# A change to a kernel

A Trainium2 kernel in raw Bass. Each change is traced through the code before it is run; then its result is given, and at the end why.

## The inputs

From the reference program:

~~~python
D_MODEL = 1024
BATCH = 1
SEQ = 256
DEPTH = 2
GRID_W = 64
CTX_LEN = 256
N_MIXERS = 4
Q_BLOCK = 128
ROPE_BASE = 10000.0
EPS = 1e-6
ADA_CHUNKS = 6
RET_HEADS = 4
RET_DK = D_MODEL // RET_HEADS
RET_DV = 2 * RET_DK
RET_CHUNK = 128
DIFF_HEADS = 8
DIFF_DH = D_MODEL // (2 * DIFF_HEADS)
DIFF_DV = 2 * DIFF_DH
NA_HEADS = 16
NA_DH = D_MODEL // NA_HEADS
NA_WIN_H = 8
NA_WIN_W = 16
MLA_HEADS = 16
MLA_Q_RANK = 256
MLA_KV_RANK = 128
MLA_NOPE = 64
MLA_ROPE = 32
MLA_V = 64
MLA_QK = MLA_NOPE + MLA_ROPE
FFN_HIDDEN = -(-8 * D_MODEL // (3 * 256)) * 256
CHUNK = 64
D_FF = 4096
LN_EPS = 1e-5
NORM_EPS = 1e-6
H_A = 4
DK_A = 128
DV_A = 128
CONV_K = 4
A_QK = H_A * DK_A
A_V = H_A * DV_A
H_B = 4
D_B = 128
B_PREV = 8
REL_CLIP = 128
B_W = H_B * D_B
H_C = 8
HKV_C = 2
G_C = H_C // HKV_C
D_C = 64
WINDOW = 128
C_PREV = WINDOW // CHUNK
C_Q = H_C * D_C
C_KV = HKV_C * D_C
N_BRANCH = 3
IN_SPLITS = (A_QK, A_QK, A_V, H_A, H_A, A_V, B_W, B_W, B_W, C_Q, C_KV, C_KV)
D_IN = sum(IN_SPLITS)
def setup_inputs(seed=0):
    out = dict(first_inputs(seed))
    for name, value in second_inputs(seed + 1).items():
        if name != "x":
            out[name + "_2"] = value
    return out
def setup_inputs(seed=0):
    import zlib
    import numpy as np
    out = dict(_drawn_inputs(seed))
    spreads = {}
    factors = {'ret_norm_g': 8.0,
     'diff_q_norm_g': 8.0,
     'diff_k_norm_g': 8.0,
     'diff_lambda': 8.0,
     'diff_subln_g': 25.116,
     'b_in_2': 8.0,
     'a_log_2': 4.779,
     'gdn_norm_g_2': 44.279,
     'rel_bias_2': 29.55,
     'sinks_2': 30.62,
     'b_gate_2': 8.0}
    for name, (base, spread) in spreads.items():
        noise = np.random.default_rng([zlib.crc32(name.encode()), seed]).standard_normal(out[name].shape)
        drawn = base * np.exp(spread * noise) if base else spread * noise
        out[name] = jnp.asarray(drawn.astype(out[name].dtype))
    for name, factor in factors.items():
        out[name] = (out[name] * factor).astype(out[name].dtype)
    return out
~~~

## The kernel

This version passes the check below. Parts that the changes do not touch are left out, as marked.

~~~python
import math
from contextlib import ExitStack
import numpy as np
import concourse.bass as bass
from concourse import mybir
F32 = mybir.dt.float32
F32R = mybir.dt.float32r
ALU = mybir.AluOpType
ACT = mybir.ActivationFunctionType
AX = mybir.AxisListType.X
P = 128
D = 1024
DC = D // P
T = 256
TT = 2 * T
CTX, LAT = slice(0, T), slice(T, TT)
EPS = 1e-6
LN_EPS = 1e-5
RET_H, RET_VB = 4, 4
# ... lines 20 to 25 left out
RAW, SPLIT = 4, 2
# ... lines 27 to 42 left out
    for name, tiles, groups in phases:
# ... lines 44 to 55 left out
def build(nc, ws, xt, col1, row1, col2, row2, relb, cst, ret_cst, ret_dist, c64, crow, aw, out):
    KB = 1024
    base = -(-nc.sbuf_base // 64) * 64
    def at(name, shape, kb, dtype=F32):
# ... lines 60 to 64 left out
    h_hi = at("h_hi", [P, DC, TT], 64, F32R)
    h_lo = at("h_lo", [P, DC, TT], 80, F32R)
# ... lines 67 to 73 left out
    ident, ones, ones64, rot_ret, rot_diff, swap64 = (cs[:, i, :] for i in range(6))
# ... lines 75 to 94 left out
    QK = at("QK", [P, 16, TT], AR)
    V = at("V", [P, RET_H, 4, TT], AR + 32)
    DM = at("DM", [P, RET_H, 4, T], AR + 64)
    rope_r = at("rope_r", [P, 2, 2, T], AR + 80)
    dist = at("dist", [P, 4, 4, T], AR + 32)
    expd = at("expd", [P, 2, 4, T], AR + 48)
    rtmp = at("rtmp", [P, 2, 2, T], AR + 84)
    att = at("att", [P, 2, 6, T], AR + 84)
    nrm = at("nrm", [P, 2, TT], AR + 96)
# ... lines 104 to 178 left out
    with ExitStack() as ctx:
        ps = ctx.enter_context(nc.psum_tensor("ps", [P, 8, 512], F32))
# ... lines 181 to 187 left out
        (mean_ready, sq_ready, square_sum, std_ready, scaled, normed, lgam_exp, lgam_one,
         lgam_ln, decays_exp, decays_ready, lgam_ready) = map(sem, (
            "mean_ready", "sq_ready", "square_sum", "std_ready", "scaled", "normed",
            "lgam_exp", "lgam_one", "lgam_ln", "decays_exp", "decays_ready", "lgam_ready"))
        (rot_ready, rot_taken, att_ready, att_decayed, ho_ready, ho_var, ho_std, ho_normed, ho_turned, ho_copied,
         ada_taken) = map(sem, (
            "rot_ready", "rot_taken", "att_ready", "att_decayed", "ho_ready", "ho_var", "ho_std", "ho_normed",
            "ho_turned", "ho_copied", "ada_taken"))
# ... lines 196 to 225 left out
        (logit_in, dist_in, lam_in, band_in, mod_scaled, lgam_abs, za_ready, centred) = map(sem, (
            "logit_in", "dist_in", "lam_in", "band_in", "mod_scaled", "lgam_abs", "za_ready",
            "centred"))
        block = ctx.enter_context(nc.Block())
        def tiles(phase, layer, eng, body, first=0, count=None, per=4):
            n0, _, total = PH[phase]
            count = total - first if count is None else count
            turns = count // per
            done = 0
            if turns > 1:
                with eng.Fori(0, turns) as i:
                    for u in range(per):
                        body(i, u, n0 + first + u, i * (per // 4) + layer * (NL // 4))
# ... lines 239 to 250 stand in the diff
            return 2 if r < 12 else r % 2
        def query_cols(q):
            return slice(T + q * P, T + q * P + P) if q < 2 else slice((q - 2) * P, (q - 1) * P)
        def group(phase, layer, g):
            return layer * GL + g + PH[phase][1]
        def raw_slot(s):
# ... lines 257 to 266 left out
        def _(sp):
# ... lines 268 to 277 left out
            sp.dma_start(out, X[:, :, LAT]).then_inc(out_done, 16)
            sp.wait_ge(out_done, 16)
        @block.gpsimd
        def _(pool):
            pool.dma_start(cs[:], cst[:, 0:768].rearrange("p (a b) -> p a b", b=P)).then_inc(consts_in, 16)
            pool.dma_start(lgam[:], row1[:, 0:8]).then_inc(logit_in, 16)
            pool.wait_ge(tile_used, ADA_FIRST - 1 + SPLIT)
# ... lines 285 to 296 stand in the diff
            pool.dma_start(lamv[:], row1[:, 8:264].rearrange("p (a b) -> p a b", b=64)).then_inc(lam_in, 16)
            pool.wait_ge(sums_taken, group("ffn_out1", 0, 2) + 2)
            pool.dma_start(bandB[:], cst[:, 1280:1792].rearrange("p (a b) -> p a b", b=T)).then_inc(band_in, 16)
            pool.dma_start(bandC[:], cst[:, 1792:2304].rearrange("p (a b) -> p a b", b=T)).then_inc(band_in, 16)
            pool.dma_start(m64[:], c64[:, 0:10 * CH].rearrange("p (a b) -> p a b", b=CH)).then_inc(band_in, 16)
            pool.dma_start(mk[:], c64[:, 10 * CH:10 * CH + 2 * P].rearrange("p (a b) -> p a b", b=P)
# ... lines 303 to 317 left out
        def _(pe):
# ... lines 319 to 331 left out
            def wide(phase, layer, rhs_hi, rhs_lo, width, first=0, count=None, ring=False, blocks=None, early=None):
                if width == T and not ring:
                    pe.wait_ge(sums_taken, group(phase, layer, first + 2))
                    pass_wait()
                def body(i, u, s, turn):
                    wait_tile(s, turn)
                    ahead = 1 if width == TT else -1
                    pe.wait_ge(sums_taken, group(phase, layer, i * 4 + first + u + ahead))
                    b = pair(phase, first + u) if width == TT else bank(phase, first + u)
                    o = [ps[:, b + mi, 0:TT] if width == TT else ps[:, b, mi * T:(mi + 1) * T] for mi in range(2)]
                    if blocks is not None and first + u == 0:
                        for c in range(DC):
                            pe.wait_ge(block_ready, blocks + c + 1)
                            pass_wait()
                            for mi in range(2):
                                ins = product(o[mi], mi * DC + c, s, rhs_hi[:, c, :], rhs_lo[:, c, :],
                                              c == 0 and (mi == 0 or width == TT),
                                              c == DC - 1 and (mi == 1 or width == TT))
                    else:
                        for mi in range(2):
                            if mi and early is not None:
                                early(first + u)
                            for c in range(DC):
                                ins = product(o[mi], mi * DC + c, s, rhs_hi[:, c, :], rhs_lo[:, c, :], c == 0, c == DC - 1)
                    ins.then_inc(tile_used, 1)
                tiles(phase, layer, pe, body, first, count, per=4 if early is None else 16)
            def values(phase, layer, x_hi, x_lo, nblk, first, count, after=None):
                def body(i, u, s, turn):
                    wait_tile(s, turn)
                    pe.wait_ge(sums_taken, group(phase, layer, i * 4 + first + u + (1 if nblk == 4 else -1)))
                    b = pair(phase, first + u) if nblk == 4 else bank(phase, first + u)
                    for kb in range(nblk):
                        o = ps[:, b + kb // 2, (kb % 2) * T:(kb % 2 + 1) * T].rearrange("p (a b) -> p a b", b=P)
                        for c in range(DC):
                            tok = slice(kb * P, kb * P + P)
                            ins = product_rows(o, slice(c, 16, DC), s, x_hi[:, c, tok], x_lo[:, c, tok],
                                               c == 0, c == DC - 1)
                    ins.then_inc(tile_used, 1)
                    if after is not None:
                        after(u)
                tiles(phase, layer, pe, body, first, count, per=4 if after is None else 16)
            def deep(phase, layer, rhs_hi, rhs_lo, width, parts, complete, early=None):
                def body(i, u, s, turn):
                    wait_tile(s, turn)
                    q = u % parts
                    if q == 0:
                        pe.wait_ge(sums_taken, group(phase, layer, u // parts + 1))
                    if u == parts - 1:
                        pe.wait_ge(operand_ready, complete)
                        pass_wait()
                    b = pair(phase, u // parts)
                    for mi in range(2):
                        if mi and early is not None:
                            early(u)
                        for c in range(DC):
                            ins = product(ps[:, b + mi, 0:width], mi * DC + c, s, rhs_hi[:, q * DC + c, :],
                                          rhs_lo[:, q * DC + c, :], q == 0 and c == 0, q == parts - 1 and c == DC - 1)
                    ins.then_inc(tile_used, 1)
                tiles(phase, layer, pe, body, per=4 * parts)
            def ffn_out(phase, cols, number, after=None):
                width = cols.stop - cols.start
                pe.wait_ge(sums_taken, group(phase, 0, 2))
                def body(first):
                    def run(i, u, s, turn):
                        wait_tile(s, turn)
                        for ci in range(2):
                            blk = bass.ds(i * 8 + 2 * (u + first) + ci, 1)
                            for m in range(DC):
                                ins = product(ps[:, m, 0:width], ci * DC + m, s, hid_hi[:, blk, cols], hid_lo[:, blk, cols],
                                              first == 0 and ci == 0, False)
                        ins.then_inc(tile_used, 1)
                    return run
                def last(i, u, s, turn):
                    wait_tile(s, turn)
                    for m in range(DC):
# ... lines 407 to 410 left out
                        if after is not None and m >= 3:
                            after(m - 3)
                tiles(phase, 0, pe, body(0), 0, 1)
                tiles(phase, 0, pe, body(1), 1, 8)
                tiles(phase, 0, pe, body(9), 9, 1)
                tiles(phase, 0, pe, last, 10, 1)
# ... lines 417 to 432 left out
            def x_block(c):
                return X[:, c, LAT]
# ... lines 435 to 438 left out
            def layer_norm(q, phase, layer, start=True):
                added_squares(q, T, SQ_LAT, q - 1)
                pe.wait_ge(sums_taken, group(phase, layer, 4) + 2)
                pass_wait()
                block_sums(x_block, (6, 7), start=start).then_inc(mean_ready, 1)
                squares(q, LAT, range(6, DC), SQ_LAT)
# ... lines 445 to 482 left out
            ada_turn(ADA_FIRST - 1, 7)
            pe.wait_ge(mod_ready, ADA_FIRST)
            wide("ret_qkv", 0, h_hi, h_lo, TT, 0, 4, blocks=0)
            pe.wait_ge(operand_ready, 1)
            wide("ret_qkv", 0, h_hi, h_lo, TT, 4, 4)
# ... lines 488 to 503 stand in the diff
                        ins = mm(ps[:, 4 + kb // 2, (kb % 2) * T:(kb % 2 + 1) * T],
                                 QK[:, 8 + 2 * h + c, own * P:own * P + P], QK[:, 2 * h + c, cols],
# ... lines 506 to 539 stand in the diff
            wide("ffn_in0", 0, h_hi, h_lo, TT, 0, 4, blocks=DC)
            pe.wait_ge(operand_ready, 3)
            wide("ffn_in0", 0, h_hi, h_lo, TT, 4)
            pe.wait_ge(operand_ready, 4)
            ffn_out("ffn_out0", slice(0, TT), 0, lambda c: squares(2, slice(0, TT), [c], SQ, 0))
            squares(2, slice(0, TT), range(5, DC), SQ, 0)
            def projection():
                for u in range(20):
# ... lines 548 to 551 left out
                    pe.wait_ge(sums_taken, group("diff_in", 0, u) + 1)
                    b = u % 2
                    if u == 0:
                        for c in range(DC):
                            pe.wait_ge(block_ready, 2 * DC + c + 1)
                            for mi in range(2):
                                ins = product(ps[:, b, mi * T:(mi + 1) * T], mi * DC + c, s, h_hi[:, c, LAT],
                                              h_lo[:, c, LAT], c == 0 and mi == 0, c == DC - 1 and mi == 1)
# ... lines 560 to 562 left out
                    elif k == 0:
                        for mi in range(2):
                            for c in range(DC):
                                ins = product(ps[:, b, mi * T:(mi + 1) * T], mi * DC + c, s, h_hi[:, c, LAT],
                                              h_lo[:, c, LAT], c == 0, c == DC - 1)
# ... lines 568 to 570 left out
                    elif k < 3:
                        if u == 1:
                            pe.wait_ge(operand_ready, 5)
                        for c in range(DC):
                            ins = product(ps[:, b, :], (k - 1) * DC + c, s, h_hi[:, c, :], h_lo[:, c, :],
# ... lines 576 to 579 left out
                    else:
                        for kb in (2 * (k - 3), 2 * (k - 3) + 1):
                            o = ps[:, b, (kb % 2) * T:(kb % 2 + 1) * T].rearrange("p (a b) -> p a b", b=P)
                            for c in range(DC):
                                tok = slice(kb * P, kb * P + P)
                                ins = product_rows(o, slice(c, 16, DC), s, h_hi[:, c, tok], h_lo[:, c, tok],
                                                   c == 0, c == DC - 1)
                                if c == DC - 1 and kb % 2:
# ... lines 588 to 593 left out
            def diff_scores(r):
# ... lines 595 to 597 left out
                elif r > 13:
                    pe.wait_ge(s_exp, r - 1)
                elif r:
# ... lines 601 to 609 left out
            def diff_turn(r):
# ... lines 611 to 613 left out
                elif 12 <= r < 14:
                    pe.wait_ge(sums_taken, group("diff_in", 0, 20) + 2)
                elif r >= 14:
                    pe.wait_ge(s_copied, r - 1)
                for kb in range(4):
                    ins = nc.tensor.transpose(ps[:, turn_bank(r), kb * P:kb * P + P], P1[:, r % 2, kb * P:kb * P + P], ident)
                ins.then_inc(s_turned, 1)
            def diff_values(h):
# ... lines 622 to 626 left out
                for kb in range(4):
                    ins = mm(ps[:, 3, 0:T], V1[:, kb, h * P:h * P + P], PT1[:, h % 2, kb, :],
                             start=kb == 0, stop=kb == 3)
# ... lines 630 to 633 left out
            def qk_sum(w, k):
# ... lines 635 to 637 left out
                elif k == 1 and w:
                    pe.wait_ge(drot_taken, 2 * w - 1)
                elif k == 2:
# ... lines 641 to 647 left out
            def turned_key(w):
                pe.wait_ge(qk_ready, 2 * w + 2)
                pe.wait_ge(qk_sums_taken, 3 * w + 3)
                mm(ps[:, 6, :].rearrange("p (a b) -> p a b", b=T), rot_diff, QK1[:, 4 + 2 * w:6 + 2 * w, LAT],
# ... lines 652 to 710 left out
            with pe.Fori(0, LAYERS2) as layer:
# ... lines 712 to 726 left out
                def key_value(i, u, s, turn):
                    wait_tile(s, turn)
                    pe.wait_ge(sums_taken, group("w_in", layer, 15))
# ... lines 730 to 739 left out
                def rates(i, u, s, turn):
                    wait_tile(s, turn)
                    pe.wait_ge(sums_taken, group("w_in", layer, 16))
# ... lines 743 to 755 left out
                def weights():
                    turn = layer * (NL // 4)
                    for k in range(12):
                        s = PH["w_gate"][0] + k
                        b = low_bank("w_gate", k)
                        for j in range(2 * DC):
                            if j == 0:
                                wait_tile(s, turn)
                                pe.wait_ge(sums_taken, group("w_gate", layer, k + (1 if k else 2)))
# ... lines 765 to 770 left out
                    for u in range(4):
                        s = PH["w_br"][0] + u
                        br = u // 2 + 1
                        for j in range(16):
                            if j == 0:
                                wait_tile(s, turn)
                            if j % 8 == 0:
                                pe.wait_ge(sums_taken, group("w_br", layer, 2 * u + j // 8 + 1))
# ... lines 779 to 958 left out
                def branch(i, u, s, turn):
                    wait_tile(s, turn)
                    for half in range(2):
                        g = 2 * (u + 4) + half
                        pe.wait_ge(sums_taken, group("w_br", layer, g + 1))
# ... lines 964 to 970 left out
                tiles("w_br", layer, pe, branch, 4, 2)
                have(4)
                def mixer_sums(u):
                    if u == 2:
                        centre(layer * 3 + 5)
                    elif u == 3:
                        pe.wait_ge(sums_taken, group("w_out", layer, 3) + 2)
                        pass_wait()
                        block_sums(x_block, (4, 5), stop=False)
                wide("w_out", layer, m_hi, m_lo, T, early=mixer_sums)
                layer_norm(layer * 3 + 5, "w_out", layer, False)
                wide("ff2_in", layer, l_hi, l_lo, T, 0, 4, blocks=layer * 3 * DC + 6 * DC)
                have(5)
                wide("ff2_in", layer, l_hi, l_lo, T, 4, ring=True)
# ... lines 985 to 987 left out
        def _(act):
            fn = nc.scalar.activation
            def split_hi(s, turn):
                act.wait_ge(raw_full[raw_slot(s)], turn * 16 + 16 * (s // 4 + 1))
                act.wait_ge(tile_used, turn * 4 + s + 1)
                nc.scalar.copy(w_hi[:, s % SPLIT], raw[:, raw_slot(s)]).then_inc(hi_done, 1)
            def only_split(phase, layer, first=0, count=None, per=4):
                tiles(phase, layer, act, lambda i, u, s, turn: split_hi(s + SPLIT, turn), first, count, per)
# ... lines 996 to 1010 left out
            def scales(q, cols, gains, hi, sq=None):
                for c in range(DC):
                    act.wait_ge(scaled, q * DC + c + 1)
                    v = X[:, c, cols] if sq is None else sq[:, c, 0:cols.stop - cols.start]
                    for part, (gain, shift) in gains(c):
                        fn(v[:, part], v[:, part], ACT.Identity, bias=shift, scale=gain)
# ... lines 1017 to 1023 left out
            def layer_norm(q, phase, layer, gains):
                s, turn = PH[phase][0] + PH[phase][2] - 1 + SPLIT, layer * (NL // 4)
                next_hi(q, s, turn, 0)
                act.wait_ge(sums_taken, group(phase, layer, 4) + 2)
                squares(q, LAT, range(6, DC), SQ_LAT)
# ... lines 1029 to 1033 left out
                scales(q, LAT, gains, l_hi)
            def ada_gains(layer, which, parts):
                def of(c):
                    return [(part, (mod[:, layer, 8 * (which + 1) + c, j:j + 1], mod[:, layer, 8 * which + c, j:j + 1]))
                            for part, j in parts]
# ... lines 1039 to 1044 left out
            def swiglu(phase, layer, dst, width, number):
                def body(i, u, s, turn):
                    if width == T:
                        split_hi(s + SPLIT, turn)
                    b = pair(phase, u) if width == TT else bank(phase, u)
                    act.wait_ge(tile_used, turn * 4 + s + 1 + SPLIT)
                    act.wait_ge(sums_taken, group(phase, layer, i * 4 + u + 1))
                    fn(dst[:, u % 2, 0:width], ps[:, b, 0:width], ACT.Silu).then_inc(silu_ready, 1)
                    if width == TT:
                        split_hi(s + SPLIT, turn)
                        next_aT((FFN_IN_ADA + FFN_OUT_ADA)[u + 1])
                tiles(phase, layer, act, body, per=4 if width == T else 32)
            both = [(CTX, 0), (LAT, 1)]
# ... lines 1058 to 1081 left out
            for c in range(DC):
                act.wait_ge(scaled, c + 1)
                for part, (gain, shift) in ada_gains(0, 0, both)(c):
                    ins = fn(SQ[:, c, part], SQ[:, c, part], ACT.Identity, bias=shift, scale=gain)
                if c % 2:
                    ins.then_inc(shifted, 1)
                else:
                    act.drain()
                    nc.scalar.copy(h_hi[:, c, :], SQ[:, c, :]).then_inc(normed, 2)
# ... lines 1091 to 1093 left out
            def next_aT(many):
                for _ in range(many):
                    n = next(aT_count)
                    if n >= 2:
                        act.wait_ge(aT_used, n - 1)
                    act.dma_start(aT[:, n % 2], aw[n]).then_inc(aT_full[n % 2], 16)
            act.wait_ge(c_rows_in, 16)
            fn(c_rows[:], c_rows[:], ACT.Silu).then_inc(c_rows_ready, 1)
            logs_and_exps()
            next_aT(2)
            act.wait_ge(lgam_abs, 1)
            fn(small[:, 0:8], small[:, 0:8], ACT.Exp).then_inc(lgam_exp, 1)
            act.wait_ge(lgam_one, 1)
            fn(small[:, 8:16], rr[:, 0:8], ACT.Ln).then_inc(lgam_ln, 1)
            def ret_decays(i, u, s, turn):
                split_hi(s + SPLIT, turn)
                next_aT(RET_QKV_ADA[u + 1] if u else 0)
                h = u // 2
                if u == 1:
                    act.wait_ge(lgam_ready, 1)
                    act.wait_ge(dist_in, 16)
                if u % 2 == 1:
                    if h:
                        act.wait_ge(decays_ready, h)
                    for d in range(2):
                        fn(expd[:, d], dist[:, d], ACT.Exp, scale=lgam[:, 4 * d + h:4 * d + h + 1]
                           ).then_inc(decays_exp, 1)
            tiles("ret_qkv", 0, act, ret_decays, 0, 2 * RET_H, per=2 * RET_H)
            only_split("ret_qkv", 0, 2 * RET_H)
            logs_and_exps()
            def head_copy(j):
# ... lines 1125 to 1131 stand in the diff
                    rstd = softx[:, j % 2, 8:9]
                    fn(rstd, softx[:, j % 2, 7:8], ACT.Ln, bias=eps_col[:, 0:1])
                    act.drain()
                    fn(rstd, rstd, ACT.Exp, scale=-0.5).then_inc(ho_std, 1)
                if j >= 2:
                    head_copy(j - 2)
            next_aT(RET_G_ADA[0])
            def gate_silu(i, u, s, turn):
                b = pair("ret_g", u)
                act.wait_ge(tile_used, turn * 4 + s + 1 + SPLIT)
                act.wait_ge(sums_taken, group("ret_g", 0, i * 4 + u + 2))
                fn(gs[:], ps[:, b:b + 2, :], ACT.Silu).then_inc(silu_ready, 1)
                split_hi(s + SPLIT, turn)
                next_aT((RET_G_ADA + RET_OUT_ADA)[u + 1])
            tiles("ret_g", 0, act, gate_silu, per=16)
            logs_and_exps()
            def split_ada(phase, plan):
                def body(i, u, s, turn):
                    split_hi(s + SPLIT, turn)
                    next_aT(plan[u + 1])
                return body
            tiles("ret_out", 0, act, split_ada("ret_out", RET_OUT_ADA), 0, 6, per=16)
            act.wait_ge(sums_taken, group("ret_out", 0, 3) + 2)
            squares(1, slice(0, TT), range(6), SQ_RET)
            only_split("ret_out", 0, 6, 1)
            last = PH["ret_out"][0] + 7 + SPLIT
            next_hi(1, last, 0, 0)
            act.wait_ge(sums_taken, group("ret_out", 0, 4) + 2)
            squares(1, slice(0, TT), range(6, DC), SQ_RET)
            next_hi(1, last, 0, 1)
            rms_root(1, TT)
            act.wait_ge(mod_scaled, 2)
            scales(1, slice(0, TT), ada_gains(0, 3, both), h_hi, SQ_RET)
            next_aT(FFN_IN_ADA[0])
            swiglu("ffn_in0", 0, fs, TT, 8)
            logs_and_exps()
            tiles("ffn_out0", 0, act, split_ada("ffn_out0", FFN_OUT_ADA), 0, 10, per=16)
# ... lines 1169 to 1176 left out
            scales(2, slice(0, TT), ada_gains(1, 0, both), h_hi, SQ)
            logs_and_exps()
            def qk_square(w, k):
                act.wait_ge(sums_taken, group("diff_in", 0, 5 * w + k + 1) + 2)
# ... lines 1181 to 1205 left out
            def diff_split(n):
                split_hi(PH["diff_in"][0] + n, 0)
# ... lines 1208 to 1251 left out
            only_split("diff_out", 0, 0, 3)
            act.wait_ge(sums_taken, group("diff_out", 0, 3) + 2)
            squares(3, LAT, range(6), SQ_LAT)
            last = PH["diff_out"][0] + 3 + SPLIT
            next_hi(3, last, 0, 0)
            act.wait_ge(sums_taken, group("diff_out", 0, 4) + 2)
            squares(3, LAT, range(6, DC), SQ_LAT)
# ... lines 1259 to 1261 left out
            scales(3, LAT, ada_gains(1, 3, [(slice(0, T), 1)]), h_hi[:, :, LAT], SQ_LAT)
            swiglu("ffn_in1", 0, fs, T, 30)
            only_split("ffn_out1", 0, 0, 10)
            for c in range(DC):
                act.wait_ge(x_ready, DC + c + 1)
                nc.scalar.copy(l_hi[:, c, :], X[:, c, LAT]).then_inc(first_hi, 1)
            only_split("ffn_out1", 0, 10, 1)
            with act.Fori(0, LAYERS2) as layer:
                swiglu("ff1_in", layer, gs2, T, 52)
                def ff_out(phase, n):
                    q = layer * 3 + n
                    logs_and_exps()
                    only_split(phase, layer, 0, 13)
                    act.wait_ge(centred, q - 3)
                    squares(q, LAT, range(6), SQ_LAT)
                    only_split(phase, layer, 13, 2)
# ... lines 1278 to 1280 left out
                def in_split(i, u, s, turn):
# ... lines 1282 to 1286 left out
                    else:
                        split_hi(s + SPLIT, turn)
# ... lines 1289 to 1291 left out
                    elif u == 13:
# ... lines 1293 to 1296 left out
                    elif u == 16:
# ... lines 1298 to 1304 left out
                def gate_out(k, function):
# ... lines 1306 to 1308 left out
                    act.wait_ge(sums_taken, group("w_gate", layer, k + 2))
# ... lines 1310 to 1376 left out
                act.wait_ge(sums_taken, group("w_out", layer, 3) + 2)
# ... lines 1378 to 1383 left out
        def _(dve):
            tt, ts, stt, copy = (nc.vector.tensor_tensor, nc.vector.tensor_scalar, nc.vector.scalar_tensor_tensor,
# ... lines 1386 to 1391 left out
            def ada_halves(many):
                for _ in range(many):
# ... lines 1394 to 1402 left out
                    if n % 16 == 15:
# ... lines 1404 to 1408 left out
                        if (l, b) in ((0, 47), (1, 15), (1, 47)):
                            scale = mod[:, l, b - 15:b - 7, :] if b == 47 else mod[:, l, b - 7:b + 1, :]
                            ts(scale, scale, 1.0, None, ALU.add).then_inc(mod_scaled, 1)
            def each(phase, layer, take, first=0, count=None, per=4, split_first=False, ada=None):
                def body(i, u, s, turn):
                    if split_first:
                        split_lo(s + SPLIT, turn)
                    dve.wait_ge(tile_used, turn * 4 + s + 1 + SPLIT)
                    take(i, u)
                    if not split_first:
                        split_lo(s + SPLIT, turn)
                    if ada is not None:
                        ada_halves(ada[u])
                tiles(phase, layer, dve, body, first, count, per if ada is None else 32)
# ... lines 1423 to 1436 left out
            def lo_part(q, c, lo, hi, v):
                dve.wait_ge(normed, q * DC + c + 1)
                tt(lo[:, c, :], v, hi[:, c, :].bitcast(F32), ALU.subtract).then_inc(block_ready, 1)
# ... lines 1440 to 1456 left out
            def add_blocks(known):
                ins = tt(SQ_LAT[:, 6:8, :], X[:, 0:2, LAT], X[:, 2:4, LAT], ALU.add)
                if known == 6:
                    dve.drain()
                    ins = tt(SQ_LAT[:, 6:8, :], SQ_LAT[:, 6:8, :], X[:, 4:6, LAT], ALU.add)
                ins.then_inc(x_added, 1)
            def centre(q, known):
                dve.wait_ge(mean_ready, 2 * q - 7)
                ts(rr[:, 0:T], ps[:, 4, 0:T], 1.0 / (known * P), None, ALU.mult)
                dve.drain()
                tt(X[:, :, LAT], X[:, :, LAT], rr[:, 0:T].unsqueeze(1).to_broadcast([P, DC, T]), ALU.subtract
                   ).then_inc(centred, 1)
                dve.drain()
            def layer_norm(q, phase, layer):
# ... lines 1471 to 1474 left out
                ts(off, ps[:, 4, 0:T], 1.0 / D, None, ALU.mult)
# ... lines 1476 to 1479 left out
                stt(dev, ps[:, 5, 0:T], 1.0 / D, dev, ALU.mult, ALU.subtract).then_inc(ln_var, 1)
                def less(c):
                    tt(X[:, c, LAT], X[:, c, LAT], off, ALU.subtract)
# ... lines 1483 to 1486 left out
                for c in range(DC + 2):
                    if c < DC:
                        if c:
                            dve.drain()
                        tt(X[:, c, LAT], X[:, c, LAT], dev, ALU.mult).then_inc(scaled, 1)
                    if c + 2 < DC:
                        less(c + 2)
                    if c >= 2:
                        lo_part(q, c - 2, l_lo, l_hi, X[:, c - 2, LAT])
                    if c == 5:
                        dve.wait_ge(hi_done, turn * 4 + s + 1)
                        tt(w_lo[:, raw_slot(s), 8:16], raw[:, raw_slot(s), 8:16],
                           w_hi[:, s % SPLIT, 8:16].bitcast(F32), ALU.subtract).then_inc(lo_done, 1)
                dve.drain()
                copy(small[:, 15:16], small[:, 14:15]).then_inc(operand_ready, 1)
            def swiglu(phase, layer, gates, prods, hi, lo, width, number, ada=None):
# ... lines 1503 to 1511 left out
                each(phase, layer, take, split_first=width == T, ada=ada)
# ... lines 1513 to 1525 left out
            tt(parts_sum[:], ident[0:4, 0:2], ident[0:4, 2:4], ALU.add).then_inc(tables_ready, 1)
# ... lines 1527 to 1534 left out
            def one_more(*chunks):
                dve.drain()
                for l, w in chunks:
                    ins = ts(mod[:, l, 8 * w:8 * w + 8, :], mod[:, l, 8 * w:8 * w + 8, :], 1.0, None, ALU.add)
                ins.then_inc(mod_scaled, 1)
            def ada_lo(t, count):
                dve.wait_ge(hi_done, t + 1)
                tt(w_lo[:, raw_slot(t)], raw[:, raw_slot(t)], w_hi[:, t % SPLIT].bitcast(F32), ALU.subtract
# ... lines 1543 to 1545 left out
            def first_parts(c):
                if c % 2:
                    dve.wait_ge(shifted, c // 2 + 1)
                    copy(h_hi[:, c, :], SQ[:, c, :])
# ... lines 1550 to 1552 left out
                tt(h_lo[:, c, :], SQ[:, c, :], h_hi[:, c, :].bitcast(F32), ALU.subtract).then_inc(block_ready, 1)
            for t in range(ADA_FIRST):
# ... lines 1555 to 1557 left out
                elif t == 6:
# ... lines 1559 to 1565 left out
                elif t == 4:
                    one_more((0, 1))
                elif t == 6:
# ... lines 1569 to 1590 left out
            ts(rr[:, 0:8], small[:, 0:8], 1.0, None, ALU.add).then_inc(lgam_one, 1)
            dve.wait_ge(lgam_ln, 1)
            ts(rr[:, 8:16], rr[:, 0:8], -1.0, 1e-30, ALU.add, ALU.max)
            dve.drain()
            nc.vector.reciprocal(rr[:, 8:16], rr[:, 8:16])
            dve.drain()
            tt(rr[:, 8:16], rr[:, 8:16], small[:, 0:8], ALU.mult)
            dve.drain()
            tt(small[:, 8:16], small[:, 8:16], rr[:, 8:16], ALU.mult)
            dve.drain()
            stt(lgam[:], lgam[:], 0.0, small[:, 8:16], ALU.min, ALU.subtract).then_inc(lgam_ready, 1)
# ... lines 1602 to 1647 stand in the diff
                for mi in range(2):
                    blk = i * 8 + 2 * u + mi
                    own = i * 4 + 2 * (u // 2) + 8 * (u % 2) + mi
                    stt(gp[:, mi:mi + 1, :], QK[:, bass.ds(own, 1), :], cols1[:, bass.ds(blk + C_RETG, 1)],
                        gs[:, mi:mi + 1, :], ALU.mult, ALU.mult)
                dve.drain()
                two = bass.ds(i * 4 + 2 * (u // 2) + 8 * (u % 2), 2)
                halves(y_hi[:, two, :], y_lo[:, two, :], gp[:]).then_inc(sums_taken, 1)
            each("ret_g", 0, take_g, ada=RET_G_ADA)
            dve.drain()
            copy(small[:, 15:16], small[:, 14:15]).then_inc(operand_ready, 1)
            def add_gated(layer, which, m, sums, parts):
                for part, cols, j in parts:
                    ins = stt(X[:, m, cols], sums[:, part], mod[:, layer, 8 * which + m, j:j + 1], X[:, m, cols],
                              ALU.mult, ALU.add)
                return ins
            both = [(CTX, CTX, 0), (LAT, LAT, 1)]
            lat = [(slice(0, T), LAT, 1)]
# ... lines 1666 to 1671 left out
            each("ret_out", 0, take_ret_out, 0, 7, ada=RET_OUT_ADA)
# ... lines 1673 to 1678 left out
            norm(1, slice(0, TT), h_hi[:], h_lo[:], SQ_RET)
            swiglu("ffn_in0", 0, fs, fs, hid_hi, hid_lo, TT, 8, FFN_IN_ADA)
            def ffn_out(phase, layer, number, parts, ada=None):
                each(phase, 0, lambda i, u: None, 0, 10, ada=ada)
# ... lines 1683 to 1696 left out
            norm(2, slice(0, TT), h_hi[:], h_lo[:], SQ)
# ... lines 1698 to 1711 left out
            def qk_mean(w, k):
                dve.wait_ge(qk_sums, 3 * w + k + 1)
                ts(R1[:, k], ps[:, 6 + k % 2, :], 1.0 / 64, EPS, ALU.mult, ALU.add).then_inc(qk_sums_taken, 1)
            def qk_scale(w, keys):
                dve.wait_ge(qk_std, 2 * w + keys + 1)
                some = slice(4 + 2 * w, 6 + 2 * w) if keys else slice(w, w + 1)
                gain = C_DKG if keys else C_DQG
                stt(QK1[:, some], QK1[:, some], cols1[:, gain:gain + 1], R1[:, 1:3] if keys else R1[:, 0:1],
                    ALU.mult, ALU.mult).then_inc(qk_ready, 1)
            def qk_rotate(w, keys):
                dve.wait_ge(drot_ready, 2 * w + keys + 1)
                x = QK1[:, 4 + 2 * w:6 + 2 * w, LAT] if keys else QK1[:, w, :].rearrange("p (a b) -> p a b", b=T)
                cos, sin = (rope_d[:, j].unsqueeze(1).to_broadcast([P, 2, T]) for j in range(2))
                rotate(x, ps[:, 7 - keys, :].rearrange("p (a b) -> p a b", b=T), cos, sin, dtmp).then_inc(drot_taken, 1)
            def diff_max(r):
# ... lines 1727 to 1730 left out
                ts(softx[:, r % 2, 2:4], softx[:, r % 2, 0:2], -0.125, None, ALU.mult).then_inc(s_max, 1)
            def diff_prob(r):
                dve.wait_ge(s_exp, r + 1)
                sx = softx[:, r % 2]
                nc.vector.reciprocal(sx[:, 6:8], sx[:, 4:6])
                dve.drain()
                tt(sx[:, 7:8], sx[:, 7:8], lam[:, 2:3], ALU.mult)
                if r >= 2:
                    dve.wait_ge(s_turned, r - 1)
                ts(P1[:, r % 2], E1[:, r % 2, 0], sx[:, 6:7], None, ALU.mult)
                dve.drain()
                stt(P1[:, r % 2], E1[:, r % 2, 1], sx[:, 7:8], P1[:, r % 2], ALU.mult, ALU.add).then_inc(s_prob, 1)
# ... lines 1743 to 1745 left out
            def head_var(g):
                dve.wait_ge(so_sum, g + 1)
                ts(RO1[:], ps[:, 3, :].rearrange("p (a b) -> p a b", b=T), 1.0 / P, EPS, ALU.mult, ALU.add
# ... lines 1749 to 1757 left out
            def lambdas():
# ... lines 1759 to 1762 left out
                ts(lam[:, 3:4], cols1[:, C_SUB:C_SUB + 1], 1.0 - LAMBDA_INIT, None, ALU.mult)
# ... lines 1764 to 1839 left out
            def first_lo(c):
                dve.wait_ge(first_hi, c + 1)
                tt(l_lo[:, c, :], X[:, c, LAT], l_hi[:, c, :].bitcast(F32), ALU.subtract).then_inc(block_ready, 1)
# ... lines 1843 to 1848 left out
            with dve.Fori(0, LAYERS2) as layer:
# ... lines 1850 to 1938 left out
                def in_tile(i, u, s, turn):
# ... lines 1940 to 1942 left out
                    elif u == 15:
                        dve.wait_ge(hi_done, turn * 4 + n + 1)
                        tt(w_lo[:, raw_slot(n), 0:DC, 0:8], raw[:, raw_slot(n), 0:DC, 0:8],
                           w_hi[:, n % SPLIT, 0:DC, 0:8].bitcast(F32), ALU.subtract).then_inc(lo_done, 1)
# ... lines 1947 to 1964 left out
                def soft_max(r):
# ... lines 1966 to 1968 left out
                    sx = softx[:, r % 2]
# ... lines 1970 to 1987 left out
                def soft_prob(r):
                    dve.wait_ge(b_exp, layer * 12 + r + 1)
                    sx = softx[:, r % 2]
# ... lines 1991 to 2016 left out
                def rates_mid():
                    dve.wait_ge(g_exp, layer + 1)
                    ts(bt[:, 4], bt[:, 2], 1.0, None, ALU.add).then_inc(g_mid, 1)
# ... lines 2020 to 2082 left out
                ts(DT[:], DT[:], 0.0, None, ALU.min).then_inc(gd_diff, 1)
# ... lines 2084 to 2091 left out
                def part(t, g):
# ... lines 2093 to 2120 left out
                def early_branch(k):
                    if k == 0:
                        dve.wait_ge(gates_ready, layer + 1)
                        dve.wait_ge(sums_taken, group("w_gate", layer, 12) + 2)
# ... lines 2125 to 2129 left out
                for lv in range(1, 6):
                    for g in range(2):
                        dve.wait_ge(inv_p, layer * 12 + lv * 2 + g + 1)
                        copy(part(Pm, g), sums_part(4 + 3 * g)).then_inc(inv_pc, 1)
# ... lines 2134 to 2146 left out
                    for g in range(2):
# ... lines 2148 to 2152 left out
                        else:
                            tt(TU[:, g, 1], TU[:, g, 1], sums_part(5 + g, T), ALU.subtract).then_inc(inv_next, 1)
# ... lines 2155 to 2163 left out
                for n in range(4):
# ... lines 2165 to 2170 left out
                    if n < 3:
                        for h in (0, 2, 1, 3):
                            new = ps[:, 6 + h // 2, (h % 2) * P:(h % 2) * P + P]
                            to = Sst[:, (n + 1) % 2, h, :]
# ... lines 2175 to 2252 left out
def constants():
    i = np.arange(P)
    ident = np.eye(P)
# ... lines 2256 to 2291 left out
    dist = np.stack([fwd, bwd, m_f, m_b], 1).astype(np.float32)
# ... lines 2293 to 2302 left out
def kernel(**inp):
# ... lines 2304 to 2307 left out
    ada = blocks1024(a["ada_w"][0])
# ... lines 2309 to 2360 left out
    cst, rope, dist, c64 = constants()
# ... lines 2362 to 2372 left out
~~~

## The check

Each version is built for the chip and then run in the instruction-level simulator with its race detector on. The run must end, and the outputs must be finite and agree with the reference within bounds. A version can fail by a data race, a semaphore race, a deadlock, NaN or inf, wrong values, a read of memory that it has not written, or a refusal by the build. The simulator fills memory that was never written with NaN and refuses most reads of bytes that still belong to an earlier tile. The race detector takes semaphore waits and drains, with what follows from them, as order. Queue order serves between TensorE's matmuls and transposes, except in the row-tile case below; on another engine it does not order a compute instruction's write after an earlier compute instruction's read, whatever the distance. It also counts as data races, when nothing orders them, two engines on one PSUM bank and 32-partition quadrant, reads included; two matmuls from different row tiles of one tiling mode into one bank and quadrant; and two Pool instructions in which different Q7 cores both read or both write the same 16 partitions, the cores being counted from each operand's start partition. A wait on an engine's compute instruction covers its earlier compute instructions. Most reads of SBUF or PSUM bytes last written under another tensor's name are refused, padding included.

## Change 1, to the kernel above

~~~diff
--- before.py
+++ after.py
@@ -239,12 +239,12 @@
                 done = turns * per
             for u in range(done, count):
                 body(0, u, n0 + first + u, layer * (NL // 4))
-        RET_QKV_ADA = [0] + [2] * 8 + [0] * 7
+        RET_QKV_ADA = [0, 2, 1, 2, 1, 2, 1, 2, 1, 1, 1, 1, 1, 0, 0, 0]
         RET_G_ADA = [1] * 8
         RET_OUT_ADA = [1, 1, 1, 1, 2, 1, 1, 0]
         FFN_IN_ADA = [2, 1] * 11
         FFN_OUT_ADA = [2, 2, 2, 2, 2, 2, 2, 1, 0, 0, 0]
-        HO_BANK = [0, 1, 3]
+        HO_BANK = [0, 1, 3] * 4 + [4, 5, 6, 4]
         def score_bank(r):
             return 4 if r < 13 else 4 + 2 * (r % 2)
         def turn_bank(r):
@@ -285,12 +285,6 @@
             pool.dma_start(c_rows[:], crow.rearrange("p (a b) -> p a b", b=D)).then_inc(c_rows_in, 16)
             pool.dma_start(dist[:], ret_dist).then_inc(dist_in, 16)
             pool.dma_start(rope_r[:], ret_cst).then_inc(tables_in, 16)
-            for h in range(RET_H):
-                pool.wait_ge(decays_exp, 2 * h + 2)
-                pool.wait_ge(dist_in, 16)
-                nc.gpsimd.tensor_tensor(expd[:], expd[:], dist[:, 2:4], ALU.mult)
-                pool.drain()
-                nc.gpsimd.tensor_tensor(DM[:, h], expd[:, 0], expd[:, 1], ALU.add).then_inc(decays_ready, 1)
             pool.wait_ge(sums_taken, group("ffn_out0", 0, 2) + 2)
             pool.wait_ge(aT_used, len(ADA_HALVES))
             pool.dma_start(rope_d[:], cst[:, 768:1280].rearrange("p (a b) -> p a b", b=T)).then_inc(tables_in, 16)
@@ -488,16 +482,15 @@
             def rotated(r):
                 if r == 0:
                     pe.wait_ge(sums_taken, group("ret_qkv", 0, 8) + 2)
-                elif r >= 4:
+                if r >= 4:
                     pe.wait_ge(rot_taken, r - 3)
                 mm(ps[:, 4 + r % 4, :].rearrange("p (a b) -> p a b", b=T), rot_ret, QK[:, 2 * r:2 * r + 2, LAT],
                    start=True, stop=True).then_inc(rot_ready, 1)
-            values("ret_qkv", 0, h_hi, h_lo, 4, 8, 8, after=rotated)
-            pe.wait_ge(sums_taken, group("ret_qkv", 0, 16) + 2)
-            pe.wait_ge(rot_taken, 8)
             def ret_scores(h, part):
                 if part == 0 and h:
                     pe.wait_ge(att_decayed, h)
+                elif part == 0:
+                    pe.wait_ge(rot_taken, 8)
                 for kb in range(3 * part, 3 * part + 3):
                     own, cols = (kb, LAT) if kb < 4 else (kb - 4, CTX)
                     for c in range(2):
@@ -506,34 +499,40 @@
                                  start=c == 0, stop=c == 1)
                 if part:
                     ins.then_inc(att_ready, 1)
+            def beside_value(u):
+                if u < 4:
+                    rotated(2 * u)
+                    rotated(2 * u + 1)
+                elif u == 5:
+                    ret_scores(0, 0)
+                    ret_scores(0, 1)
+            values("ret_qkv", 0, h_hi, h_lo, 4, 8, 8, after=beside_value)
+            pe.wait_ge(sums_taken, group("ret_qkv", 0, 16) + 2)
             def head_turned(j):
                 pe.wait_ge(ho_normed, j + 1)
                 if j:
                     pe.wait_ge(ho_copied, j)
                 for b in range(4):
-                    ins = nc.tensor.transpose(ps[:, 2, b * P:b * P + P], nrm[:, j % 2, b * P:b * P + P], ident)
+                    ins = nc.tensor.transpose(ps[:, 2 if j < 12 else 7, b * P:b * P + P], nrm[:, j % 2, b * P:b * P + P], ident)
                 ins.then_inc(ho_turned, 1)
-            ret_scores(0, 0)
-            ret_scores(0, 1)
-            for j in range(18):
+            for j in range(16):
                 h, q = j // 4, j % 4
-                if j < 16:
-                    if q == 0:
-                        pe.wait_ge(att_decayed, h + 1)
-                    if j >= 3:
-                        pe.wait_ge(ho_normed, j - 2)
-                    keys = [(kb, kb) for kb in range(4)] if q < 2 else [(kb, 4 + kb) for kb in range(2)]
-                    for n, (kb, ka) in enumerate(keys):
-                        ins = mm(ps[:, HO_BANK[j % 3], :], att[:, h % 2, ka, (q % 2) * P:(q % 2) * P + P], V[:, h, kb, :],
-                                 start=n == 0, stop=n == len(keys) - 1)
-                    ins.then_inc(ho_ready, 1)
+                if q == 0:
+                    pe.wait_ge(att_decayed, h + 1)
+                if 3 <= j < 12 or j == 15:
+                    pe.wait_ge(ho_normed, j - 2)
+                keys = [(kb, kb) for kb in range(4)] if q < 2 else [(kb, 4 + kb) for kb in range(2)]
+                for n, (kb, ka) in enumerate(keys):
+                    ins = mm(ps[:, HO_BANK[j], :], att[:, h % 2, ka, (q % 2) * P:(q % 2) * P + P], V[:, h, kb, :],
+                             start=n == 0, stop=n == len(keys) - 1)
+                ins.then_inc(ho_ready, 1)
                 if j >= 2:
                     head_turned(j - 2)
                 if q == 1 and h < 3:
                     ret_scores(h + 1, 0)
                     ret_scores(h + 1, 1)
-            pe.wait_ge(ho_copied, 16)
-            wide("ret_g", 0, h_hi, h_lo, TT)
+            pe.wait_ge(ho_copied, 12)
+            wide("ret_g", 0, h_hi, h_lo, TT, early=lambda u: (head_turned(14), head_turned(15)) if u == 0 else None)
             deep("ret_out", 0, y_hi, y_lo, TT, 2, 2)
             added_squares(1, TT, SQ_RET, 1)
             squares(1, slice(0, TT), range(6, DC), SQ_RET)
@@ -1125,7 +1124,7 @@
                 h, q = j // 4, j % 4
                 act.wait_ge(ho_turned, j + 1)
                 to = QK[:].rearrange("p (x y) t -> p x y t", x=2)[:, :, 2 * h:2 * h + 2, query_cols(q)]
-                nc.scalar.copy(to, ps[:, 2, :].rearrange("p (x y c) -> p x y c", x=2, y=2)).then_inc(ho_copied, 1)
+                nc.scalar.copy(to, ps[:, 2 if j < 12 else 7, :].rearrange("p (x y c) -> p x y c", x=2, y=2)).then_inc(ho_copied, 1)
             for j in range(18):
                 if j < 16:
                     act.wait_ge(ho_var, j + 1)
@@ -1602,46 +1601,59 @@
             def take_qk(i, u):
                 b = pair("ret_qkv", u)
                 copy(QK[:, bass.ds(i * 8 + 2 * u, 2), :], ps[:, b:b + 2, :]).then_inc(sums_taken, 1)
+            def make_decays(h):
+                dve.wait_ge(dist_in, 16)
+                dve.wait_ge(decays_exp, 2 * h + 2)
+                tt(expd[:, :, 2:4], expd[:, :, 2:4], dist[:, 2:4, 2:4], ALU.mult)
+                dve.drain()
+                tt(DM[:, h], expd[:, 0], expd[:, 1], ALU.add).then_inc(decays_ready, 1)
+            def take_qk_decays(i, u):
+                take_qk(i, u)
+                if u and u % 2 == 0:
+                    make_decays(u // 2 - 1)
             def take_v(i, u):
                 b = pair("ret_qkv", u)
                 dst = V[:, bass.ds(i * 2 + u // 2, 1), :, (u % 2) * T:(u % 2 + 1) * T]
                 copy(dst.rearrange("p a b c -> p (a b) c"), ps[:, b:b + 2, :].rearrange("p b (a c) -> p (b a) c", c=T)
                      ).then_inc(sums_taken, 1)
-            each("ret_qkv", 0, take_qk, 0, 8, ada=RET_QKV_ADA)
+            each("ret_qkv", 0, take_qk_decays, 0, 8, ada=RET_QKV_ADA)
+            make_decays(3)
             def rotate(x, sums, cos, sin, tmp):
                 tt(tmp[:, 0], x, cos, ALU.mult)
                 tt(tmp[:, 1], sums, sin, ALU.mult)
                 dve.drain()
                 return tt(x, tmp[:, 0], tmp[:, 1], ALU.add)
-            dve.wait_ge(decays_ready, RET_H)
             dve.wait_ge(tables_in, 16)
-            def take_v_rotate(i, u):
-                take_v(i, u)
-                dve.wait_ge(rot_ready, u + 1)
-                rotate(QK[:, 2 * u:2 * u + 2, LAT], ps[:, 4 + u % 4, :].rearrange("p (a b) -> p a b", b=T),
-                       rope_r[:, 0], rope_r[:, 1], rtmp).then_inc(rot_taken, 1)
-                dve.drain()
-            each("ret_qkv", 0, take_v_rotate, 8, 8, ada=RET_QKV_ADA[8:])
             def decays(h):
                 dve.wait_ge(att_ready, h + 1)
                 stt(att[:, h % 2, 0:4, :], ps[:, 4:6, :].rearrange("p b (a c) -> p (b a) c", c=T), 0.0625, DM[:, h],
                     ALU.mult, ALU.mult)
                 stt(att[:, h % 2, 4:6, :], ps[:, 6, :].rearrange("p (a c) -> p a c", c=T), 0.0625, DM[:, h, 2:4],
                     ALU.mult, ALU.mult).then_inc(att_decayed, 1)
-            decays(0)
+            def take_v_rotate(i, u):
+                take_v(i, u)
+                if u < 4:
+                    for r in (2 * u, 2 * u + 1):
+                        dve.wait_ge(rot_ready, r + 1)
+                        rotate(QK[:, 2 * r:2 * r + 2, LAT], ps[:, 4 + r % 4, :].rearrange("p (a b) -> p a b", b=T),
+                               rope_r[:, 0], rope_r[:, 1], rtmp).then_inc(rot_taken, 1)
+                        dve.drain()
+                elif u == 6:
+                    decays(0)
+            each("ret_qkv", 0, take_v_rotate, 8, 8, ada=RET_QKV_ADA[8:])
             for j in range(16):
                 h, q = j // 4, j % 4
                 if q == 2 and h < 3:
                     decays(h + 1)
                 dve.wait_ge(ho_ready, j + 1)
                 sx = softx[:, j % 2]
-                nc.vector.bn_stats(sx[:, 0:6], ps[:, HO_BANK[j % 3], :])
+                nc.vector.bn_stats(sx[:, 0:6], ps[:, HO_BANK[j], :])
                 dve.drain()
                 nc.vector.bn_aggr(sx[:, 6:8], sx[:, 0:6]).then_inc(ho_var, 1)
                 dve.wait_ge(ho_std, j + 1)
                 if j >= 2:
                     dve.wait_ge(ho_turned, j - 1)
-                ts(nrm[:, j % 2], ps[:, HO_BANK[j % 3], :], sx[:, 6:7], sx[:, 8:9], ALU.subtract, ALU.mult).then_inc(ho_normed, 1)
+                ts(nrm[:, j % 2], ps[:, HO_BANK[j], :], sx[:, 6:7], sx[:, 8:9], ALU.subtract, ALU.mult).then_inc(ho_normed, 1)
             dve.wait_ge(ho_copied, 16)
             def take_g(i, u):
                 dve.wait_ge(silu_ready, i * 4 + u + 1)
~~~

### Trace

1. The hunks, in order.
 - Constants: `RET_QKV_ADA` and `HO_BANK` are rewritten, the latter with 16 entries over banks 0, 1, 3, then 4, 5, 6, 4.
 - Pool: the decay loop goes (expd, dist, DM; waits on decays_exp and dist_in; increments of decays_ready).
 - PE: rotations run two per value tile for u 0 to 3, and `ret_scores(0, *)` runs after u = 5. The head loop is 16 trips, turns from j = 12 use bank 7, and turns 14 and 15 move into `ret_g` through `early`.
 - ACT: `head_copy` reads bank 7 for j >= 12.
 - DVE: `make_decays` replaces Pool's work, rotations are paired, `decays(0)` sits at u = 6, and banks are indexed `HO_BANK[j]`.

2. The consumer side of `RET_QKV_ADA`. DVE runs `each("ret_qkv", 0, take_qk_decays, 0, 8, ada=RET_QKV_ADA)`, then `each(..., take_v_rotate, 8, 8, ada=RET_QKV_ADA[8:])`. After each tile, `ada_halves(ada[u])` consumes that many halves. The old list sums to 8 * 2 = 16. The new one is 0+2+1+2+1+2+1+2 = 11 over the first eight tiles, then 1+1+1+1+1 = 5 over value tiles u = 0 to 4: 16 again.

3. The producer side. ACT loads the halves in `next_aT`: `act.dma_start(aT[:, n % 2], aw[n]).then_inc(aT_full[n % 2], 16)`. Its printed calls up to the head loop are `next_aT(2)` and, in `ret_decays`, `next_aT(RET_QKV_ADA[u + 1] if u else 0)` for u = 0 to 7. The latter covers list indices 2 to 8. No hunk alters them. Next comes `only_split("ret_qkv", 0, 2 * RET_H)`, whose body is `split_hi(s + SPLIT, turn)` alone and loads nothing.

4. Do the two counts agree? Old: 2 + 7 * 2 = 16 loads, and 16 halves consumed, all issued by index 8 because the old entries from 9 on are zero. New: 2 + (1+2+1+2+1+2+1) = 2 + 10 = 12 loads against 16 halves. Entries 9 to 12, each 1, are never issued by ACT in this phase. The suspicion is a shortfall of four.

5. Could some other printed call supply them in time? After `only_split` and `logs_and_exps()`, ACT enters `for j in range(18)`, which begins with `act.wait_ge(ho_var, j + 1)`. The next load is `next_aT(RET_G_ADA[0])`, after that loop. ho_var comes from DVE's `bn_aggr`, which follows both ret_qkv `each` calls. Running ahead cannot help either: aT has two slots, used as `n % 2`, with `act.wait_ge(aT_used, n - 1)`.

6. The trips by hand. DVE's first eight tiles consume halves 0 to 10. Value tile u = 0 (index 8) consumes half 11, the twelfth and last loaded. At value tile u = 1, DVE takes the sums, rotates r = 2 and 3, does `split_lo`, then runs `ada_halves(1)` for n = 12. The body of `ada_halves` is left out. However, aT_full is the semaphore that `next_aT` raises on completion of a load, and half 12 is not loaded until ACT passes `ho_var >= 16`. So DVE stops in tile u = 1, ACT ends up at the split of a tile that PE has not freed, or at ho_var >= 1, and PE stops for want of DVE's sums_taken and w_lo. That is a cycle. If the hidden body somehow omitted the wait, half 12 would be computed from unrelated bytes.

7. A second count confirms it. Later consumption is 8 (`RET_G_ADA`), 8 (`RET_OUT_ADA`), 33 (`FFN_IN_ADA`) and 15 (`FFN_OUT_ADA`), and the ACT calls printed for those phases use the same lists with one index of look-ahead. So the old totals balance at 80 each, while the new version issues 76. Pool's `pool.wait_ge(aT_used, len(ADA_HALVES))` also stands on the full count.

8. Decays on DVE. ACT at u = 3 waits `decays_ready >= 1`; `make_decays(0)` runs in DVE's u = 2 after decays_exp 2 from ACT's u = 1. At u = 5 and 7 the pattern repeats with 2 and 3, and `make_decays(3)` runs after the eight tiles with decays_exp 8. No cycle here. Multiplying only `[:, :, 2:4]` assumes the masks of blocks 0 and 1 are ones; the lines of `constants()` that would show it are left out.

9. V over dist and expd. V starts at AR + 32 like dist, and expd is at AR + 48. Value u = 0 writes V[:, 0], at AR + 32 to 40, which is `dist[:, 0:2]`; ACT's reads of it are covered by decays_exp >= 8. `dist[:, 2:4]` (AR + 40) is met at u = 2 and expd at u = 4, after the drains in the rotations. That closes.

10. Rotations and scores. PE's r = 4 waits rot_taken 1, given by DVE in tile u = 0; banks 4 to 7 cycle with that wait. `ret_scores(0, *)` waits rot_taken 8 before writing banks 4 to 6. Sound in order, though never reached.

11. Head banks. j = 12, 13, 14 write banks 4, 5, 6 after `att_decayed >= 4`, which follows DVE's reads of head 3's scores. j = 15 reuses bank 4 after ho_normed 13. Bank 7's last rotation was read by rot_taken 8. `ho_copied >= 12` implies ho_turned 12 and so ho_normed 12, which frees banks 0, 1, 2 and 3 for `ret_g`. No collision appears.

12. Weighing. The bank and decay changes hold on the printed lines. The ADA schedule does not: DVE is asked for 16 halves in ret_qkv and ACT issues 12 before waiting on DVE's later work. The fault is met on every schedule, at value tile u = 1. The forecast is that the run hangs there; the hidden body of `ada_halves` is an unseen part.

Verdict before the run: it deadlocks (chance of passing: 4 in 100).

### Result

The version deadlocked.

~~~text
DeadlockException: Deadlock detected!
simulate(): machine quiescent with 6 timeline(s) still parked — deadlock:
  Core 0: DVE waits for ACT, ACT waits for PE, PE waits for DVE.
  The program has branches, so an instruction said to be still to come may never run.
  Core 0: DVE is stuck at I-13794 (Drain, just before kernel.py:1399): aT_full0 (Sem234) is 96 and must be >= 112. ACT I-11722 (DMACopy, kernel.py:1098) would add 16, but comes 75 instructions after I-11604, where ACT is stuck; 31 more instructions would add to it.
  Core 0: ACT is stuck at I-11604 (TensorCopy, kernel.py:992): tile_used (Sem106) is 22 and must be >= 23. PE I-1355 (Matmult, kernel.py:323) would add 1, but comes 96 instructions after I-1259, where PE is stuck; 153 more instructions would add to it.
  Core 0: PE is stuck at I-1259 (EventSemaphore, just before kernel.py:321): lo_done (Sem105) is 20 and must be >= 21. DVE I-13812 (TensorTensor, kernel.py:1388) would add 1, but comes 14 instructions after I-13794, where DVE is stuck; 163 more instructions would add to it.
  Core 0: SP is stuck at I-16936 (FusedRegOps, just before kernel.py:275): tile_used (Sem106) is 22 and must be >= 23. PE I-1355 (Matmult, kernel.py:323) would add 1, but comes 96 instructions after I-1259, where PE is stuck; 153 more instructions would add to it.
  Core 0: PL is stuck at I-228 (EventSemaphore, just before kernel.py:290): sums_taken (Sem107) is 12 and must be >= 54. DVE I-13798 (TensorCopy, kernel.py:1617) would add 1, but comes 3 instructions after I-13794, where DVE is stuck; 133 more instructions would add to it.
~~~

## Trying a fix

Step 6 found this. `aT_full0` at 96 counts the six even halves 0 to 10; DVE needs 112, half 12, from the `next_aT` DMA at line 1098, beyond ACT's stop. The value-tile splits must load entries 9 to 15 of `RET_QKV_ADA`, keeping the new schedule.

~~~diff
--- before.py
+++ after.py
@@ -1119,5 +1119,8 @@
                            ).then_inc(decays_exp, 1)
             tiles("ret_qkv", 0, act, ret_decays, 0, 2 * RET_H, per=2 * RET_H)
-            only_split("ret_qkv", 0, 2 * RET_H)
+            def value_split(i, u, s, turn):
+                split_hi(s + SPLIT, turn)
+                next_aT((RET_QKV_ADA + [0])[2 * RET_H + u + 1])
+            tiles("ret_qkv", 0, act, value_split, 2 * RET_H, per=16)
             logs_and_exps()
             def head_copy(j):
~~~

ACT now issues 12 + 4 = 16 halves in ret_qkv. Half 12 waits for `aT_used` 11, given by DVE's tile 7, and half 15 for 14, given by tile 10, so no cycle arises. `per=16` unrolls the eight tiles, as the counter needs. The remaining risks lie in code never reached: the head banks, the turns inside `ret_g`, and the masks assumed to be one in blocks 0 and 1. The waits recount soundly, so passing is likelier than not. Chance of passing: 83 in 100.

The patched version passed the check.

The run confirms that entries 9 to 12, loaded beside the value splits, end the deadlock; the version was not run on a chip. The patch cures the fault and gives up nothing of the change. That DVE gives the `aT_used` counts guesses at the left-out `ada_halves`. The forecast's "code never reached" is false for the masks: `make_decays` ran in DVE's first eight tiles. The bank and turn hunks were not tested alone.

## Why change 1 failed

The deciding rule, from the code and the message, is that a wait passes only if its increments can come first: a half that DVE consumes must be loaded before ACT reaches a wait that needs what DVE does after that half. Here ACT stopped at the `tile_used` wait of `split_hi`, which needs PE, which needs a `lo_done` that DVE gives only after half 12. The later `act.wait_ge(ho_var, j + 1)` also stands before the next load. Before the change the twos of `RET_QKV_ADA` ended at index 8, the last that `ret_decays` visits, so the split-only tail had nothing to load. A chip would hang too: the Trainium skill's page on debugging hangs lists unsatisfiable semaphore waits as a cause.

The trace in hindsight. Step 4 decided it, with 12 loads against 16 halves. Step 6 placed the stop rightly at u = 1, and of the two wants that it gives PE, the message shows the one that holds it, `lo_done`; in `values` the wait on `sums_taken` comes only after `wait_tile`. Of its two places for ACT, the message shows the first, the split.

Step 10's "though never reached" is false for the rotations: DVE takes r = 0 to 3 before half 12, as step 6 itself says. `ret_scores` was indeed not reached.

Step 6 inferred the wait inside the left-out `ada_halves`; the message confirms it. Step 8's unseen masks and step 11's banks, with `pair` left out, are untouched by the deadlock; the patched version keeps those lines and passes, which settles them for the simulator only.

To carry over. When a schedule list shared by a loader on one engine and a consumer on another is re-spread, sum it separately over the indices that each side's printed calls actually visit. Check that every consumed item is loaded before the loader reaches a wait that depends, directly or through another engine, on what the consumer does after taking that item.
